# A change to a kernel

A Trainium2 kernel in raw Bass. Each change is traced through the code before it is run; then its result is given, and at the end why.

## The inputs

From the reference program:

~~~python
D_MODEL = 1024
BATCH = 1
SEQ = 256
DEPTH = 2
D_MLSTM = D_MODEL
N_MLSTM_HEADS = 4
MLSTM_HEAD_DIM = D_MLSTM // N_MLSTM_HEADS
D_CONV = D_MODEL
N_CONV_GROUPS = 8
D_MIX = D_MLSTM + D_CONV
D_IN_PROJ = 2 * D_MLSTM + 2 * D_CONV
MLSTM_CONV_K = 4
CONFORMER_CONV_K = 31
CHUNK = 128
D_FF = 4 * D_MODEL
N_ADA = 6
EPS = 1e-6
DEPTH_2 = 1
MEM_LEN = 256
RMS_EPS = 1e-6
NEG_INF = -1e30
FORCE = 1e6
POOL_WINDOWS = (2, 4, 8, 16)
POOL_GROUPS = len(POOL_WINDOWS)
POOL_GROUP_DIM = D_MODEL // 8
POOL_WIDTH = POOL_GROUPS * POOL_GROUP_DIM
NSA_HEADS = 16
NSA_KV_HEADS = 4
NSA_GROUP = NSA_HEADS // NSA_KV_HEADS
HEAD_DIM = 64
NSA_WIDTH = NSA_HEADS * HEAD_DIM
KV_WIDTH = NSA_KV_HEADS * HEAD_DIM
CMP_LEN = 32
CMP_STRIDE = 16
SEL_BLOCK = 64
N_SELECT = 16
WINDOW = 512
NSA_Q_BLOCK = 64
X_HEADS = 4
X_HEAD_DIM = 128
X_WIDTH = X_HEADS * X_HEAD_DIM
N_BUCKETS = 32
MAX_DISTANCE = 128
PEER_HEADS = 8
N_KEYS = 128
N_EXPERTS = N_KEYS * N_KEYS
PEER_QDIM = 256
PEER_HALF = PEER_QDIM // 2
def setup_inputs(seed=0):
    out = dict(first_inputs(seed))
    for name, value in second_inputs(seed + 1).items():
        if name != "x":
            out[name + "_2"] = value
    return out
def setup_inputs(seed=0):
    import zlib
    import numpy as np
    out = dict(_drawn_inputs(seed))
    spreads = {}
    factors = {'b_conv_m': 5.224,
     'g_mh': 3.716,
     'b_dw': 3.966,
     'g_cn': 2.967,
     'b_cn': 8.0,
     'pe_k_2': 64.0,
     'g_mem_2': 8.0,
     'g_ffn_2': 5.874,
     'rel_bias_2': 3.061,
     'pool_scale_2': 3.895}
    for name, (base, spread) in spreads.items():
        noise = np.random.default_rng([zlib.crc32(name.encode()), seed]).standard_normal(out[name].shape)
        drawn = base * np.exp(spread * noise) if base else spread * noise
        out[name] = __import__('jax').numpy.asarray(drawn.astype(out[name].dtype))
    for name, factor in factors.items():
        out[name] = (out[name] * factor).astype(out[name].dtype)
    return out
~~~

## The kernel

This version passes the check below. Parts that the changes do not touch are left out, as marked.

~~~python
from contextlib import ExitStack
import concourse.bass as bass
import numpy as np
from concourse import mybir
ALU = mybir.AluOpType
ACT = mybir.ActivationFunctionType
AX = mybir.AxisListType
F32 = mybir.dt.float32
U32 = mybir.dt.uint32
P = 128
T = 256
D = 1024
CT = D // P
DEPTH = 2
H = 4
DH = 256
# ... lines 17 to 29 left out
B_ADA, G_PRE_MIX, G_PRE_MLP, G_POST_MIX, G_POST_MLP = 0, 48, 56, 64, 72
B_CONV_M, G_MH, B_DW, G_CN, B_CN = 80, 88, 96, 104, 112
W_DW, W_CONV = 120, 368
NPC = 400
NH, G, R, HD = 16, 4, 4, 64
N_BUCKETS = 32
CMP_LEN, CMP_STRIDE = 32, 16
NCMP = (T - CMP_LEN) // CMP_STRIDE + 1
# ... lines 38 to 84 left out
def job_columns(a, name, l, j):
# ... lines 86 to 99 left out
    base = name.rstrip("0123456789")
    j = int(name[len(base):])
    if base in ("pool", "qx", "gm"):
        c = {"pool": 0, "qx": QX0, "gm": GM0}[base] + 256 * j
        return a["w_in_2"][0][:, c:c + 256]
    if base in ("memk", "memv"):
        c = 512 * (base == "memv") + 256 * j
        return a["w_mem_kv_2"][0][:, c:c + 256]
    if base in ("pool_out", "x_out"):
# ... lines 109 to 161 left out
def build_program(nc, a, out):
    ctx = ExitStack()
    with ctx:
        def sb(name, shape, dt=F32):
            return ctx.enter_context(nc.sbuf_tensor(name, shape, dt))
        ring = sb("ring", [P, RING, SLOT])
        xT = sb("xT", [P, CT, T])
        hT = sb("hT", [P, CT, T])
        tmp = sb("tmp", [P, CT, T])
        region = sb("region", [P, 32768])
        at = 0
        def cut(n):
            nonlocal at
            at += n
            return region[:, at - n:at]
# ... lines 177 to 208 left out
        bias = [piece(26624, 2048).rearrange("p (h t) -> p h t", h=NH), piece(28672, 4096).rearrange("p (h t) -> p h t", h=NH)]
        blk = tmp[:, :, :].rearrange("p c t -> p (c t)")[:, 0:1920].rearrange("p (m g c i) -> p m g c i", m=2, g=2, i=CMP_LEN)
        win = [tmp[:, 0:4, :], tmp[:, 4:8, :]]
# ... lines 212 to 217 left out
        g_ffn = tmp[:, 4:8, :].rearrange("p c t -> p (c t)")
# ... lines 219 to 224 left out
        cand = tmp[:, 0:2, :]
        g_fin = ring[:, 0, 0:D]
        y_acc, xy_acc, yg_acc, y_sq, yg_sq, xy = (tmp[:, k, :] for k in range(6))
        y_diag, x_diag = tmp[:, 6, :], tmp[:, 7, :]
        wvT = tmp[:, :, :]
        y = hT
        small = sb("small", [P, 3584])
        def small_piece(lo, n, rows=P):
            return small[0:rows, lo:lo + n]
        pc = sb("pc", [P, DEPTH, NPC])
        modc = sb("modc", [P, DEPTH, 48])
        mod_scale = sb("mod_scale", [P, DEPTH, 4, CT])
        mod_sum = sb("mod_sum", [P, DEPTH * ADA_TILES])
# ... lines 238 to 244 stand in the diff
        causal = sb("causal", [P, 2, T])
        wpg = small_piece(1504, 512).rearrange("p (g d) -> p g d", g=4)
        pick = small_piece(2048, 1024).rearrange("p (h q) -> p h q", h=CT)
# ... lines 248 to 257 stand in the diff
        ada_first = region[:, 0:16384].rearrange("p (j m d) -> p j m d", j=PAIRS, d=D)
        zrow = small_piece(3072, 256, H)
        rows = small_piece(1536, 512, H).rearrange("p (s t) -> p s t", s=2)
        rcol = sb("rcol", [P, 2, H])
        wlog = small_piece(0, 512).rearrange("p (s t) -> p s t", s=2)
        sT = small_piece(512, 512).rearrange("p (s t) -> p s t", s=2)
        en_b = small_piece(1024, 256)
        den = small_piece(1280, 256)
        pc2 = sb("pc2", [P, 20])
        pe_T = sb("pe_T", [P, 2, CMP_LEN])
        wgn = small_piece(0, 384).rearrange("p (k n) -> p k n", k=CT)
        bgate = small_piece(448, 96).rearrange("p (s n) -> p s n", s=2)
        has = sb("has", [P, 1])
        cmpc = small_piece(384, 60).rearrange("p (m g c) -> p m g c", m=2, g=2)
        cmp_rows = small_piece(3072, 256, 2 * NCMP)
        vc = small_piece(544, 256, NCMP).rearrange("p (g e) -> p g e", g=2)
        pcmp = small_piece(800, 120).rearrange("p (b r c) -> p b r c", b=2, r=R)
        pcmpT = small_piece(920, 512, NCMP).rearrange("p (r t) -> p r t", r=R)
        stat = small_piece(1432, 72).rearrange("p (b n m r) -> p b n m r", b=2, n=3, m=3)
        rc = piece(21504, 1024).rearrange("p (g t) -> p g t", g=4)
        mstat = sb("mstat", [P, 2, 2])
        warm = sb("warm", [P, 1])
        top_v = small_piece(0, 64).rearrange("p (c k) -> p c k", k=TOPK)
        top_i = small_piece(256, 64).bitcast(U32).rearrange("p (c k) -> p c k", k=TOPK)
        top_f = small_piece(512, 64).rearrange("p (c k) -> p c k", k=TOPK)
        best = small_piece(768, 32).rearrange("p (c k) -> p c k", k=TOPK)
        pos = small_piece(896, 32).bitcast(U32).rearrange("p (c k) -> p c k", k=TOPK)
        half = small_piece(1024, 64).bitcast(U32).rearrange("p (c k) -> p c k", c=2)
        half_f = small_piece(1280, 64).rearrange("p (c k) -> p c k", c=2)
        part = small_piece(1536, 64).rearrange("p (c k) -> p c k", c=2)
        ids = small_piece(1792, 256).bitcast(U32)
        gate = small_piece(2048, 256).rearrange("p (u k) -> p u k", k=TOPK)
        gsum = sb("gsum", [P, 2 * PH])
        dots = small_piece(2304, 256).rearrange("p (u k) -> p u k", k=TOPK)
        wgt = small_piece(2560, 256).rearrange("p (u k) -> p u k", k=TOPK)
        iota16 = sb("iota16", [P, TOPK])
        bias_dram = nc.dram_tensor("bias_dram", (P, NH, 512), F32, kind="Internal").ap()
        pj = [ctx.enter_context(nc.psum_tensor(f"pj{i}", [P, 2, T], F32)) for i in range(2)]
        st = ctx.enter_context(nc.psum_tensor("st", [P, CT, T], F32))
        ms = [ctx.enter_context(nc.psum_tensor(f"ms{i}", [P, 2, T], F32)) for i in range(2)]
        sems = {}
        def sem(name):
            if name not in sems:
                sems[name] = ctx.enter_context(nc.semaphore(name))
            return sems[name]
        ring_full = [sem(f"ring_full{i}") for i in range(RING)]
        jobs = weight_jobs()
        job_at = {j: n for n, j in enumerate(jobs)}
        full_at = []
        for n, j in enumerate(jobs):
# ... lines 308 to 315 left out
        for (g, s), names in zip(UNITS, FILL):
            for k, name in enumerate(names):
# ... lines 318 to 331 left out
        def _(sp):
            sp.dma_start(c_act, a["c"].partition_broadcast(P)).then_inc(sem("c_in"), 16)
            n = 0
            for what in EARLY:
                if what == "x":
                    sp.dma_start(xT[:, :, :], a["x_cols"]).then_inc(sem("x_in"), 16)
                elif what == "cols":
                    sp.dma_start(pc[:, :, :], a["cols"]).then_inc(sem("params_in"), 16)
                elif what == "ring":
                    sp.dma_start(ring[:, n, :], a["ring_w"][n]).then_inc(ring_full[n], 16)
                    n += 1
                else:
                    j = int(what[3:])
                    sp.dma_start(ada_first[:, j], a["ada_first"][j]).then_inc(sem(f"ada_first{j}"), 16)
            sp.dma_start(pc2[:, :], a["cols2"]).then_inc(sem("params2_in"), 16)
            sp.dma_start(pe_T[:, :, :], a["pe_cols"]).then_inc(sem("params2_in"), 16)
            def load_layer(l):
                if l:
                    sp.wait_ge(sem("head_done"), H * l)
                sp.dma_start(wqkv[:, :, :, :], a["wqkv"][l]).then_inc(sem("wqkv_in"), 16)
                sp.dma_start(wg[:, :, :], a["wg"][l]).then_inc(sem("wg_in"), 16)
                if l:
                    sp.wait_ge(sem("x_spread"), 2 * l)
# ... lines 355 to 361 stand in the diff
                    sp.dma_start(ring[:, n % RING, :], a["ring_w"][n]).then_inc(ring_full[n % RING], 16)
                if name == "w_in" and j == 3:
                    load_layer(l)
            sp.wait_ge(sem("slot_used"), len(jobs))
            sp.dma_start(g_fin, a["g_final_2"].partition_broadcast(P)).then_inc(sem("g_fin_in"), 16)
            sp.wait_ge(sem("u_used"), SLOTS)
            for n, (s, lo, hi) in enumerate(((0, 0, D), (1, 0, 512), (1, 512, D))):
                sp.wait_ge(sem("out_ready"), n + 1)
                sp.dma_start(out[0, P * s:P * s + P, lo:hi], h_tok[:, s, lo:hi]).then_inc(sem("out_done"), 16)
            sp.wait_ge(sem("out_done"), 48)
        @block.gpsimd
        def _(pool):
            nc.gpsimd.memset(ident[:, :], 0.0).then_inc(sem("pool_c"), 1)
# ... lines 375 to 380 stand in the diff
            nc.gpsimd.memset(zrow[:, :], 0.0).then_inc(sem("pool_c"), 1)
            pool.wait_ge(sem("pool_c"), 4)
            nc.gpsimd.affine_select(out=ident[:, :], in_=ident[:, :], compare_op=ALU.not_equal, fill=1.0, base=0,
# ... lines 384 to 395 stand in the diff
                           allow_small_or_imprecise_dtypes=True).then_inc(sem("pool_c"), 1)
            pool.wait_ge(sem(f"ada_first{PAIRS - 1}"), 16)
            for n in range((DEPTH * ADA_TILES - ADA_FIRST) // 2):
# ... lines 399 to 412 left out
            for s in range(2):
                n = P * (s + 1)
                src = bass.AP(tensor=bias_dram.tensor, offset=255 - P * s, ap=[[NH * 512 - 1, P], [512, NH], [1, n]])
                pool.dma_start(bias[s], src).then_inc(sem("toeplitz_in"), 16)
# ... lines 417 to 447 left out
        def _(pe):
# ... lines 449 to 464 left out
            def column_sums(tiles, at):
                for k, src in enumerate(tiles):
                    for s in range(2):
                        i = nc.tensor.matmul(ms[0][:, 0, at + 2 * k + s:at + 2 * k + s + WIDE], src[:, P * s:P * s + P], ones[:, 0:WIDE], start=True, stop=True)
# ... lines 469 to 505 left out
            pe.wait_ge(sem("consts"), 1)
            for c in range(CT):
                pe.wait_ge(sem("x_squared"), c + 1)
                i = nc.tensor.matmul(ms[1][:, 0, :], ones[:, :], tmp[:, c, :], start=(c == 0), stop=(c == CT - 1))
            i.then_inc(sem("x_summed"), 1)
            for s in range(2):
                for c in range(CT):
                    i = nc.tensor.matmul(ms[0][:, 0, CT * s + c:CT * s + c + WIDE], tmp[:, c, P * s:P * s + P], ones[:, 0:WIDE], start=True, stop=True)
            i.then_inc(sem("x_summed"), 1)
            def wide_tile(job, m, b):
                w = ring_slot(job).rearrange("p (k n) -> p k n", n=256)
                for k in range(CT):
                    i = nc.tensor.matmul(b[:, m, :], w[:, k, P * m:P * m + P], hT[:, k, :], start=(k == 0), stop=(k == CT - 1))
                if m == 1:
                    i.then_inc(sem("slot_used"), 1)
            def wide(name, l, js, first_wait=None):
                if first_wait is not None:
                    banks = [take_bank(), take_bank()]
                    ws = [ring_slot((name, l, j)).rearrange("p (k n) -> p k n", n=256) for j in js[:2]]
                    for k in range(CT):
                        pe.wait_ge(sem("h_ready"), first_wait + k + 1)
                        for w, b in zip(ws, banks):
                            for m in range(2):
                                i = nc.tensor.matmul(b[:, m, :], w[:, k, P * m:P * m + P], hT[:, k, :], start=(k == 0 and m == 0), stop=(k == CT - 1 and m == 1))
# ... lines 530 to 536 left out
            def wide_first(js):
                banks = [take_bank(), take_bank()]
                def step(n, k):
                    w = ring_slot(("w_in", 0, js[n])).rearrange("p (k n) -> p k n", n=256)
                    for m in range(2):
                        i = nc.tensor.matmul(banks[n][:, m, :], w[:, k, P * m:P * m + P], hT[:, k, :], start=(k == 0 and m == 0), stop=(k == CT - 1 and m == 1))
# ... lines 543 to 551 left out
            for l in range(DEPTH):
# ... lines 553 to 556 left out
                    wide("w_in", l, W_IN_ORDER[:10], 16 * l)
                def fold_gates(c):
                    if c == 0:
                        pe.wait_ge(sem("wg_in"), 48 * (l + 1))
# ... lines 561 to 567 stand in the diff
                drained = bank
                pe.wait_ge(sem("wqkv_in"), 16 * (l + 1))
                def heads_of(m, src, ready=None):
                    for h in range(H):
# ... lines 572 to 574 left out
                        for e in range(2):
                            for d in range(2):
                                i = nc.tensor.matmul(b[:, e, :], wqkv[:, m, 2 * h + d, P * e:P * e + P], src[:, 2 * h + d, :],
# ... lines 578 to 590 left out
                for n, j in enumerate(W_IN_ORDER[10:12]):
# ... lines 592 to 595 left out
                        fold_gates(4 * n + 2 * m + 1)
                if l:
                    wide_tile(("w_in", l, 4), 0, st[:, 0:2, :])
                heads_of(0, xc, "xc_ready")
# ... lines 600 to 616 stand in the diff
                    b = take_bank()
                    for n in range(2):
                        mem_half("memk1", n, b)
                else:
# ... lines 621 to 623 left out
                for s in range(2):
                    i = nc.tensor.transpose(ms[0][:, 0, H * s:H * s + H], lrow[:, 2, P * s:P * s + P], ident[0:H, 0:H])
                i.then_inc(sem("r_turned"), 1)
                for h in range(H):
                    hn = l * H + h
                    if h == 0:
# ... lines 630 to 636 stand in the diff
                        for d in range(2):
                            i = nc.tensor.matmul(ms[1][:, s, t0:T], kT[:, 2 * h + d, P * s:P * s + P], qT[:, 2 * h + d, t0:T],
                                                 start=(d == 0), stop=(d == 1))
                    i.then_inc(sem("scores_made"), 1)
# ... lines 641 to 649 left out
                    for e in range(2):
                        for s in range(2):
                            i = nc.tensor.matmul(st[:, 6 + e, P * s:T], vtok[:, s, DH * h + P * e:DH * h + P * e + P], sT[:, s, P * s:T],
# ... lines 653 to 656 left out
                for h in range(H):
                    if h == 3:
                        keep_awake(ms[1][:, 0, :], 2)
                    pe.wait_ge(sem("head_done"), l * H + h + 1)
# ... lines 661 to 670 stand in the diff
                    i = nc.tensor.matmul(st[:, 4 + c, :], ones[:, :], U[:, 16 + c, :], start=True, stop=True)
                    if c % 2:
                        i.then_inc(sem("gn_summed"), 1)
# ... lines 674 to 677 left out
                for h in range(H):
                    i = nc.tensor.matmul(st[:, h, :], pick[:, h, :], vwide[:, :], start=True, stop=True)
# ... lines 680 to 698 left out
                    i = nc.tensor.matmul(st[:, c - 4, :], ones[:, :], U[:, 16 + c, :], start=True, stop=True)
                    if c % 2:
                        i.then_inc(sem("gn_summed"), 1)
# ... lines 702 to 708 stand in the diff
                out_half(2, begun[2], 0)
                pe.wait_ge(sem("var_inverse"), 2 * l + 2)
                for c in range(CT):
                    i = nc.tensor.matmul(st[:, c, :], pick[:, c, :], vwide[:, :], start=True, stop=True)
# ... lines 713 to 724 left out
                for j in range(16):
                    w = ring_slot(("w_ff2", l, j)).rearrange("p (k n) -> p k n", n=P)
                    if l == 0 and j == 12:
                        pe.wait_ge(sem("mem_scaled"), 1)
                        for c in range(CT):
                            for s in range(2):
                                i = nc.tensor.transpose(st[:, c, P * s:P * s + P], memtok[:, s, P * c:P * c + P], ident[:, :])
# ... lines 732 to 747 left out
            def columns(name, src, by="proj_drained", k_tiles=CT, tiles=(0, 1), last=True):
                w = second_slot(name).rearrange("p (k n) -> p k n", k=k_tiles)
                b = take_bank(by)
                for n, m in enumerate(tiles):
                    for k in range(k_tiles):
                        i = nc.tensor.matmul(b[:, n, :], w[:, k, P * m:P * m + P], src[:, k, :], start=(k == 0), stop=(k == k_tiles - 1))
# ... lines 754 to 757 left out
            def tokens(name, src):
                w = second_slot(name).rearrange("p (k n) -> p k n", k=CT)
                b = take_bank()
                for n in range(2):
                    for k in range(CT):
                        i = nc.tensor.matmul(b[:, n, :], src[:, k, P * n:P * n + P], w[:, k, :], start=(k == 0), stop=(k == CT - 1))
                i.then_inc(sem("slot_used"), 1)
            firsts = [(second_slot(name).rearrange("p (k n) -> p k n", k=CT), take_bank()) for name in ("kcmp", "vcmp")]
            for k in range(CT):
                pe.wait_ge(sem("h_ready"), 4 * CT + k + 1)
                for w, b in firsts:
                    for m in range(2):
                        i = nc.tensor.matmul(b[:, m, :], w[:, k, P * m:P * m + P], hT[:, k, :], start=(k == 0 and m == 0), stop=(k == CT - 1 and m == 1))
                    if k == CT - 1:
                        i.then_inc(sem("slot_used"), 1)
            for j in range(4):
                w = second_slot(f"q{j}").rearrange("p (k r n) -> p k r n", k=CT, r=2)
                b = take_bank()
                for r in range(2):
                    for k in range(CT):
                        i = nc.tensor.matmul(b[:, r, :], w[:, k, r, :], hT[:, k, :], start=(k == 0), stop=(k == CT - 1))
                i.then_inc(sem("slot_used"), 1)
            columns("ksel", hT)
            tokens("vsel", hT)
            columns("kwin", hT)
            tokens("vwin", hT)
# ... lines 784 to 792 left out
            for m in range(2):
                for k in range(CT):
                    i = nc.tensor.matmul(pair[0][:, m, :], w[:, k, P * m:P * m + P], hT[:, k, :], start=(k == 0), stop=(k == CT - 1))
                    if m and k == CT - 1:
                        i.then_inc(sem("slot_used"), 1)
                    i = nc.tensor.matmul(pair[1][:, 0, 48 * m:48 * m + 48], hT[:, k, P * m:P * m + P], wgn[:, k, :], start=(k == 0), stop=(k == CT - 1))
                if m == 0:
                    pe.wait_ge(sem("cmp_kept"), 1)
                    for n in range(2):
                        t = nc.tensor.transpose(ms[1][:, 0, 32 * n:32 * n + 2 * NCMP], cmp_rows[:, P * n:P * n + P], ident[0:2 * NCMP, 0:2 * NCMP])
# ... lines 803 to 873 left out
            def fill(name):
# ... lines 875 to 986 left out
        def _(act):
            steps = 0
            def link(i):
                nonlocal steps
                steps += 1
                i.then_inc(sem("act_step"), 1)
                act.wait_ge(sem("act_step"), steps)
# ... lines 994 to 997 left out
            def std_x():
# ... lines 999 to 1001 left out
                nc.scalar.activation(x_inv, x_pos, ACT.Sqrt, bias=eps_col[:, 0:1], scale=1.0 / D).then_inc(sem("x_std"), 1)
            def norm_pair(n):
                act.wait_ge(sem("sums_kept"), n + 1)
                nc.scalar.activation(y_inv, y_sum, ACT.Sqrt, bias=eps_col[:, 0:1], scale=1.0 / D).then_inc(sem("y_std"), 1)
                act.wait_ge(sem("y_inv_ready"), n + 1)
                for s in range(2):
                    i = nc.scalar.activation(y_diag[:, P * s:P * s + P], ident[:, :], ACT.Copy, scale=y_inv[:, s:s + 1])
# ... lines 1009 to 1013 left out
            for c in range(CT):
                nc.scalar.activation(tmp[:, c, :], xT[:, c, :], ACT.Square).then_inc(sem("x_squared"), 1)
            act.wait_ge(sem("consts"), 1)
            nc.scalar.activation(gsum[:, 0:1], eps_col[:, :], ACT.Sqrt)
            act.wait_ge(sem("x_summed"), 1)
            nc.scalar.activation(x_rstd, ms[1][:, 0, :], ACT.Sqrt, bias=eps_col[:, 0:1], scale=1.0 / D).then_inc(sem("x_std"), 1)
# ... lines 1020 to 1032 left out
            def finish_h(l, shift):
                nonlocal h_tiles
                for c in range(CT):
                    h_tiles += 1
                    act.wait_ge(sem("h_scaled"), h_tiles)
                    nc.scalar.activation(hT[:, c, :], hT[:, c, :], ACT.Identity, bias=modc[:, l, shift + c:shift + c + 1]).then_inc(sem("h_ready"), 1)
            def drain_y(l, which, c, job, other=None):
# ... lines 1040 to 1042 left out
                src = (other or pj[bank % 2])[:, 0, :]
                nc.scalar.activation(y[:, c, :], src, ACT.Copy, scale=mod_scale[:, l, which, c:c + 1]).then_inc(sem("y_kept"), 1)
                if c > 1:
                    act.wait_ge(sem("y_summed"), CT * n + c)
                nc.scalar.activation(y_sq if c else y_acc, src, ACT.Square).then_inc(sem("proj_drained"), 1)
# ... lines 1048 to 1056 left out
            for l in range(DEPTH):
                finish_h(l, 0)
                if l == 0:
                    nc.scalar.activation(gsum[:, 0:1], eps_col[:, :], ACT.Sigmoid)
# ... lines 1061 to 1067 left out
                for h in range(H):
                    act.wait_ge(sem("conv_m_ready"), H * l + h + 1)
                    nc.scalar.activation(xc[:, 2 * h:2 * h + 2, :], xc[:, 2 * h:2 * h + 2, :], ACT.Silu).then_inc(sem("xc_ready"), 1)
                    if h == 1:
                        drain_u(l, W_IN_ORDER[11:12])
                        act.wait_ge(sem("wvg_made"), l + 1)
                        nc.scalar.copy(wvg, ms[0][:, 0, 0:64]).then_inc(sem("wvg_kept"), 1)
                    if h:
                        drain(qT[:, 2 * h - 2:2 * h, :], ACT.Copy)
                drain(qT[:, 6:8, :], ACT.Copy)
# ... lines 1078 to 1084 stand in the diff
                link(nc.scalar.activation(fgr[:, 1, :], fgr[:, 0, :], ACT.Abs))
                link(nc.scalar.activation(fgr[:, 1, :], fgr[:, 1, :], ACT.Exp, scale=-1.0))
                nc.scalar.activation(fgr[:, 2, :], fgr[:, 1, :], ACT.Ln, bias=ones[0:H, 0:1]).then_inc(sem("softplus"), 1)
                drain_u(l, [4], st[:, 0:2, :] if l else None)
                act.wait_ge(sem("m_ready"), l + 1)
                nc.scalar.activation(rows[:, 1, :], lrow[:, 1, :], ACT.Exp, scale=-1.0).then_inc(sem("rows_ready"), 1)
# ... lines 1091 to 1094 left out
                for h in range(H):
# ... lines 1096 to 1103 left out
                    if h < 3:
                        drain_u(l, [5 + h])
                        nc.scalar.activation(gsum[:, 0:1], eps_col[:, :], ACT.Exp)
                for h in range(H):
# ... lines 1108 to 1121 stand in the diff
                    nc.scalar.activation(U[:, 16 + c, :], U[:, 16 + c, :], ACT.Silu, bias=pc[:, l, B_CN + c:B_CN + c + 1],
                                         scale=pc[:, l, G_CN + c:G_CN + c + 1]).then_inc(sem("mix_ready"), 1)
                for c in range(CT):
                    if c == 0:
# ... lines 1126 to 1138 left out
                for c in range(CT):
                    drain_y(l, 3, c, ("w_ff2", l, 2 * c + 1))
                    if l == 0 and c == 3:
# ... lines 1142 to 1144 left out
                        nc.scalar.activation(mstat[:, 1, :], mstat[:, 0, :], ACT.Sqrt, bias=eps_col[:, 0:1], scale=1.0 / D).then_inc(sem("mem_std"), 1)
                    if l == 0 and c == 5:
                        act.wait_ge(sem("mem_turned"), 1)
                        act.wait_ge(sem("params2_in"), 32)
                        for m in range(CT):
                            i = nc.scalar.activation(memT[:, m, :], st[:, m, :], ACT.Copy, scale=pc2[:, G_MEM2 + m:G_MEM2 + m + 1])
# ... lines 1151 to 1155 left out
            def drain2(dst, name, func=ACT.Copy, shape=None):
                nonlocal bank
                act.wait_ge(sem("slot_used"), job_at[(name, 2, 0)] + 1)
                src = pj[bank_of()][:, :, :]
                if shape:
                    src = src.rearrange("p a t -> p (a t)")
                bank += 1
                return nc.scalar.activation(dst, src, func).then_inc(sem("proj_drained"), 1)
# ... lines 1164 to 1191 left out
            def keep_fill(name):
# ... lines 1193 to 1196 left out
                elif name == "mix":
                    for m in range(2):
                        act.wait_ge(sem("mixed"), m + 1)
                        for k in range(2):
                            c = 2 * m + k
                            i = nc.scalar.activation(poolT[:, c, :], pj[bank_of()][:, k, :], ACT.Copy, scale=pc2[:, POOL_SC2 + c:POOL_SC2 + c + 1])
# ... lines 1203 to 1288 left out
            def diagonals(g):
                first, size = GROUPS[g]
                act.wait_ge(sem("wgt_ready"), g + 1)
                for m in range(first, first + size):
# ... lines 1293 to 1295 left out
                    nc.scalar.activation(diag[:, m % NDIAG, :], ident[:, :], ACT.Copy, scale=wgt[:, u, k:k + 1]).then_inc(sem("diag_ready"), 1)
            for s in range(2):
                act.wait_ge(sem("acc_made"), s + 1)
                link(nc.scalar.activation(h_tok[:, s, :], acc[:, s, :], ACT.Square, accum_out=mstat[:, 0, s:s + 1]))
                nc.scalar.activation(mstat[:, 1, s:s + 1], mstat[:, 0, s:s + 1], ACT.Sqrt, bias=eps_col[:, 0:1], scale=1.0 / D).then_inc(sem("row_std"), 1)
                if s:
                    gate_exp(0)
                for hf in range(2):
                    act.wait_ge(sem("tok_turned"), 2 * s + hf + 1)
                    nc.scalar.copy(hT[:, 4 * hf:4 * hf + 4, P * s:P * s + P], pj[bank_of()][:, :, :].rearrange("p a t -> p (a t)").rearrange("p (c t) -> p c t", t=P)).then_inc(sem("hp_ready"), 1)
# ... lines 1306 to 1319 left out
            def final_std(s):
                act.wait_ge(sem("v_used"), (2 * PH - 1 + s) * TOPK)
                link(nc.scalar.activation(h_tok[:, s, :], acc[:, s, :], ACT.Square, accum_out=mstat[:, 0, s:s + 1]))
                nc.scalar.activation(mstat[:, 1, s:s + 1], mstat[:, 0, s:s + 1], ACT.Sqrt, bias=eps_col[:, 0:1], scale=1.0 / D).then_inc(sem("row_std"), 1)
# ... lines 1324 to 1346 left out
            nc.scalar.activation(mstat[:, 1, 1:2], mstat[:, 0, 1:2], ACT.Sqrt, bias=mstat[:, 1, 0:1], scale=1.0 / D).then_inc(sem("row_std"), 1)
        @block.vector
        def _(dve):
# ... lines 1350 to 1356 left out
            def link(i):
                dve.wait_ge(sem("dve_step"), count(i))
# ... lines 1359 to 1425 left out
            def tap(l, dst, src, taps, w, bias, back, tiles, signal=None):
                for c in tiles:
                    wc = col(l, w, (taps - 1 - back) * CT + c)
                    if back == 0:
                        i = nc.vector.tensor_scalar(dst[:, c, :], src[:, c, :], wc, col(l, bias, c), ALU.mult, ALU.add)
                    else:
                        dve.wait_ge(sem("dve_step"), last[c])
                        i = nc.vector.scalar_tensor_tensor(dst[:, c, back:T], src[:, c, 0:T - back], wc, dst[:, c, back:T], ALU.mult, ALU.add)
# ... lines 1434 to 1449 left out
            def ada_tile(w, at=None):
                nonlocal ada_at
                at = ada_at if at is None else at
                nc.vector.tensor_tensor_reduce(w, w, c_act, 1.0, 0.0, ALU.mult, ALU.add, mod_sum[:, at:at + 1]).then_inc(sem("ada_used"), 1)
# ... lines 1454 to 1458 left out
            def first_h(c):
# ... lines 1460 to 1462 left out
                nc.vector.scalar_tensor_tensor(hT[:, c, :], xT[:, c, :], mod_scale[:, 0, 0, c:c + 1], x_rstd, ALU.mult, ALU.mult).then_inc(sem("h_scaled"), 1)
# ... lines 1464 to 1475 left out
            def modulation(l, first, last_col, kinds):
                dve.wait_ge(sem("ada_used"), ADA_TILES * l + last_col)
                link(nc.vector.tensor_tensor(modc[:, l, first:last_col], mod_sum[:, ADA_TILES * l + first:ADA_TILES * l + last_col], pc[:, l, B_ADA + first:B_ADA + last_col], ALU.add))
                for n in kinds:
                    src, g, one = ((8, G_PRE_MIX, 1.0), (32, G_PRE_MLP, 1.0), (16, G_POST_MIX, 0.0), (40, G_POST_MLP, 0.0))[n]
                    i = nc.vector.scalar_tensor_tensor(mod_scale[:, l, n, :], modc[:, l, src:src + 8], one, pc[:, l, g:g + 8], ALU.add, ALU.mult)
# ... lines 1482 to 1494 left out
                first_h(c)
            dve.wait_ge(sem("x_summed"), 2)
            invs += 1
# ... lines 1498 to 1504 stand in the diff
                long_conv(l, 2)
                short_conv(l)
                long_conv(l, 3)
                if l == 0:
                    ada_chunks(2)
# ... lines 1510 to 1516 stand in the diff
                dve.wait_ge(sem("rcol_kept"), l + 1)
                for h in range(H):
                    hn = l * H + h
# ... lines 1520 to 1525 left out
                    for s in range(2):
                        i = nc.vector.scalar_tensor_tensor(sT[:, s, P * s:T], ms[1][:, s, P * s:T], DH ** -0.5, wlog[:, s, P * s:T], ALU.mult, ALU.mult)
# ... lines 1528 to 1535 left out
                    nc.vector.tensor_tensor(tmp[:, 2 * h:2 * h + 2, :], st[:, 6:8, :], den[:, :].unsqueeze(1).broadcast_to([P, 2, T]), ALU.mult).then_inc(sem("head_done"), 1)
                if l == 0:
                    modulation(0, 16, 24, (2,))
                for h in range(H):
                    dve.wait_ge(sem("hm_summed"), H * l + (2 if h < 2 else 4))
                    for e in range(2):
                        i = nc.vector.scalar_tensor_tensor(tmp[:, 2 * h + e, :], st[:, h, :], -1.0 / DH, tmp[:, 2 * h + e, :], ALU.mult, ALU.add)
                    i.then_inc(sem("hm_centred"), 1)
                dve.wait_ge(sem("var_std"), 2 * l + 1)
                nc.vector.reciprocal(vrow, vrow).then_inc(sem("var_inverse"), 1)
                dve.wait_ge(sem("hm_spread"), l + 1)
                def times_z(b):
                    dve.wait_ge(sem("dve_step"), scaled[b])
                    nc.vector.tensor_tensor(U[:, 8 + 2 * b:10 + 2 * b, :], tmp[:, 2 * b:2 * b + 2, :], U[:, 8 + 2 * b:10 + 2 * b, :],
                                            ALU.mult).then_inc(sem("mlstm_ready"), 1)
                scaled = []
                for b in range(4):
                    for c in (2 * b, 2 * b + 1):
                        i = nc.vector.scalar_tensor_tensor(tmp[:, c, :], tmp[:, c, :], col(l, G_MH, c), st[:, c // 2, :], ALU.mult, ALU.mult)
# ... lines 1555 to 1563 left out
                dve.wait_ge(sem("var_std"), 2 * l + 2)
                nc.vector.reciprocal(vrow, vrow).then_inc(sem("var_inverse"), 1)
# ... lines 1566 to 1586 left out
            for m in range(2):
                for g in range(2):
                    for hf in range(2):
                        src = cmpT[:, m, g, 16 * hf:16 * hf + 16 * NCMP].rearrange("p (c i) -> p c i", i=16)
                        i = nc.vector.tensor_tensor(blk[:, m, g, :, 16 * hf:16 * hf + 16], src,
# ... lines 1592 to 1597 left out
            def merge(job, tiles, branch, how):
# ... lines 1599 to 1601 left out
                src = pj[b][:, :, :]
                g = gm[:, CT * branch + tiles:CT * branch + tiles + 2, :]
                dst = merged[:, tiles:tiles + 2, :]
                if how == "first":
                    i = nc.vector.tensor_tensor(dst, src, g, ALU.mult)
                    return i.then_inc(sem("merge_drained"), 1)
                link(nc.vector.tensor_tensor(g, src, g, ALU.mult))
# ... lines 1609 to 1652 left out
            def pool_windows():
# ... lines 1654 to 1656 left out
                src = poolT
                for k in range(4):
# ... lines 1659 to 1661 left out
                    src = dst
# ... lines 1663 to 1803 left out
~~~

## The check

Each version is built for the chip and then run in the instruction-level simulator with its race detector on. The run must end, and the outputs must be finite and agree with the reference within bounds. A version can fail by a data race, a semaphore race, a deadlock, NaN or inf, wrong values, a read of memory that it has not written, or a refusal by the build. The simulator fills memory that was never written with NaN and refuses most reads of bytes that still belong to an earlier tile. The race detector takes semaphore waits and drains, with what follows from them, as order. Queue order serves between TensorE's matmuls and transposes, except in the row-tile case below; on another engine it does not order a compute instruction's write after an earlier compute instruction's read, whatever the distance. It also counts as data races, when nothing orders them, two engines on one PSUM bank and 32-partition quadrant, reads included; two matmuls from different row tiles of one tiling mode into one bank and quadrant; and two Pool instructions in which different Q7 cores both read or both write the same 16 partitions, the cores being counted from each operand's start partition. A wait on an engine's compute instruction covers its earlier compute instructions. Most reads of SBUF or PSUM bytes last written under another tensor's name are refused, padding included.

## Change 1, to the kernel above

~~~diff
--- before.py
+++ after.py
@@ -238,7 +238,7 @@
         wg = sb("wg", [P, 6, H * 2 * H])
         wvg = small_piece(1024, 2 * H * 2 * H)
         x_rstd = small_piece(512, T)
-        bg = sb("bg", [2 * H, 1])
+        bg = sb("bg", [P, 1])
         ident = sb("ident", [P, P])
         ones = sb("ones", [P, P])
         eps_col = sb("eps_col", [P, 1])
@@ -248,10 +248,11 @@
         sums = sb("sums", [P, 16])
         x_sum, y_sum, xy_sum, yg_sum = (sums[:, 2 * k:2 * k + 2] for k in range(4))
         y_inv, x_inv, t_sum, x_pos = (sums[:, 2 * k:2 * k + 2] for k in range(4, 8))
-        gates = small_piece(3328, 256, 2 * H)
+        gates = small_piece(3328, 256)
         vwide = sb("vwide", [P, T])
-        vrow = vwide[0:CT, :]
+        vrow = vwide[0:64, :]
         to_row = sb("to_row", [P, CT, CT])
+        fold = to_row[:, CT - 1, :]
         grow = wqkv.rearrange("p m c e -> p (m c e)")[0:H, 0:7 * T].rearrange("p (n t) -> p n t", t=T)
         fgr = grow[:, 0:3, :]
         lrow = grow[:, 3:7, :]
@@ -355,7 +356,7 @@
                 else:
                     sp.wait_ge(sem("x_summed"), 2)
                 sp.dma_start(wvT, a["wvT"][l].rearrange("p (c d) -> p c d", d=DH)).then_inc(sem("wg_in"), 16)
-                sp.dma_start(bg[:, :], a["b_gates"][l].rearrange("(g o) -> g o", o=1)).then_inc(sem("wg_in"), 16)
+                sp.dma_start(bg[0:2 * H, :], a["b_gates"][l].rearrange("(g o) -> g o", o=1)).then_inc(sem("wg_in"), 16)
             for n, (name, l, j) in enumerate(jobs):
                 if n >= RING:
                     sp.wait_ge(sem("slot_used"), n - RING + 1)
@@ -375,6 +376,7 @@
             nc.gpsimd.memset(causal[:, :, :], 0.0).then_inc(sem("pool_c"), 1)
             nc.gpsimd.memset(pick[:, :, :], 0.0).then_inc(sem("pool_c"), 1)
             nc.gpsimd.memset(to_row[:, :, :], 0.0)
+            nc.gpsimd.memset(bg[:, :], 0.0)
             nc.gpsimd.memset(ones[:, :], 1.0)
             nc.gpsimd.memset(vwide[:, :], 0.0)
             nc.gpsimd.memset(eps_col[:, :], EPS)
@@ -384,12 +386,19 @@
                                     pattern=[[-1, P]], channel_multiplier=1)
             nc.gpsimd.affine_select(out=causal[:, :, :], in_=causal[:, :, :], compare_op=ALU.is_ge, fill=NEG, base=0,
                                     pattern=[[-P, 2], [1, T]], channel_multiplier=-1)
-            nc.gpsimd.affine_select(out=to_row[:, :, :], in_=to_row[:, :, :], compare_op=ALU.not_equal, fill=1.0, base=0,
-                                    pattern=[[1, CT], [-1, CT]], channel_multiplier=0)
-            nc.gpsimd.affine_select(out=pick[:, :, :], in_=pick[:, :, :], compare_op=ALU.not_equal, fill=1.0, base=0,
-                                    pattern=[[-1, CT], [0, P]], channel_multiplier=1).then_inc(sem("consts"), 1)
+            nc.gpsimd.affine_select(out=to_row[:, 0:CT - 1, :], in_=to_row[:, 0:CT - 1, :], compare_op=ALU.not_equal, fill=1.0, base=0,
+                                    pattern=[[1, CT - 1], [-1, CT]], channel_multiplier=0)
+            for n, at in enumerate((0, 40, 80, 120)):
+                pool.wait_ge(sem("pool_c"), 4 + n)
+                nc.gpsimd.affine_select(out=fold[:, :], in_=fold[:, :], compare_op=ALU.not_equal, fill=1.0, base=-at,
+                                        pattern=[[-1, 2 * H]], channel_multiplier=1).then_inc(sem("pool_c"), 1)
+            for q in range(2):
+                own = pick[:, :, :].rearrange("p (r q) t -> p q r t", q=2)[:, q]
+                i = nc.gpsimd.affine_select(out=own, in_=own, compare_op=ALU.not_equal, fill=1.0, base=-32 * q,
+                                            pattern=[[-1, CT // 2], [0, P]], channel_multiplier=1)
+            i.then_inc(sem("consts"), 1)
             nc.gpsimd.memset(has[:, :], 1.0).then_inc(sem("pool_c"), 1)
-            pool.wait_ge(sem("pool_c"), 5)
+            pool.wait_ge(sem("pool_c"), 9)
             nc.gpsimd.affine_select(out=has[:, :], in_=has[:, :], compare_op=ALU.is_ge, fill=0.0, base=-(CMP_LEN - 1),
                                     pattern=[[0, 1]], channel_multiplier=1)
             nc.gpsimd.iota(iota16[:, :], pattern=[[1, TOPK]], base=0, channel_multiplier=0,
@@ -561,7 +570,7 @@
                         pe.wait_ge(sem("x_sum_kept"), 1)
                     h, d = divmod(c, 2)
                     for e in range(2):
-                        i = nc.tensor.matmul(ms[0][:, 0, 8 * c:8 * c + 8], wvT[:, 2 * h + e, P * d:P * d + P], wg[:, 4 + e, 8 * h:8 * h + 8],
+                        i = nc.tensor.matmul(ms[0][:, 0, 32 * d + 8 * h:32 * d + 8 * h + 8], wvT[:, 2 * h + e, P * d:P * d + P], wg[:, 4 + e, 8 * h:8 * h + 8],
                                              start=(e == 0), stop=(e == 1))
                     if c == 2 * H - 1:
                         i.then_inc(sem("wvg_made"), 1)
@@ -600,17 +609,17 @@
                 heads_of(1, xc)
                 pe.wait_ge(sem("proj_drained"), bank)
                 pe.wait_ge(sem("wvg_kept"), l + 1)
-                n = 0
                 for m, src in enumerate((U, qT, kT)):
                     for e in range(2):
                         for h in range(H):
-                            c = 2 * h + e
-                            w = wg[:, 2 * (m - 1) + e, 8 * h:8 * h + 8] if m else wvg[:, 8 * c:8 * c + 8]
-                            i = nc.tensor.matmul(ms[0][0:2 * H, 0, :], w, src[:, c, :], start=(n == 0), stop=(n == 23))
-                            n += 1
+                            w = wg[:, 2 * (m - 1) + e, :] if m else wvg[:, 32 * e:32 * e + 32]
+                            i = nc.tensor.matmul(ms[0][32 * h:32 * h + 32, 0, :], w, src[:, 2 * h + e, :],
+                                                 start=(m == 0 and e == 0), stop=(m == 2 and e == 1))
                 i.then_inc(sem("gates_made"), 1)
                 pe.wait_ge(sem("gates_kept"), l + 1)
-                nc.tensor.matmul(ms[0][0:H, 1, :], ident[0:2 * H, H:2 * H], gates[:, :], start=True, stop=True).then_inc(sem("fg_moved"), 1)
+                for n in (1, 0):
+                    i = nc.tensor.matmul(ms[0][0:H, n, :], fold[:, H * n:H * n + H], gates[:, :], start=True, stop=True)
+                i.then_inc(sem("fg_moved"), 1)
                 if l:
                     take_bank(other=True)
                     wide_tile(("w_in", l, 4), 1, st[:, 0:2, :])
@@ -630,7 +639,7 @@
                         pe.wait_ge(sem("rcol_kept"), l + 1)
                     else:
                         pe.wait_ge(sem("head_done"), hn)
-                    nc.tensor.matmul(ms[0][:, :, :].rearrange("p a t -> p (a t)"), pick[0:H, h, :],
+                    nc.tensor.matmul(ms[0][:, :, :].rearrange("p a t -> p (a t)"), pick[0:H, 2 * h, :],
                                      rows[:, :, :].rearrange("p a t -> p (a t)"), start=True, stop=True).then_inc(sem("rows_spread"), 1)
                     for s in range(2):
                         t0 = P * s
@@ -661,10 +670,16 @@
                     for e in range(2):
                         i = nc.tensor.matmul(st[:, h, :], ones[:, :], tmp[:, 2 * h + e, :], start=(e == 0), stop=(e == 1))
                     i.then_inc(sem("hm_summed"), 1)
-                for c in range(CT):
-                    if c % 2 == 0:
-                        pe.wait_ge(sem("hm_squared"), H * l + c // 2 + 1)
-                    i = nc.tensor.matmul(ms[0][0:CT, 0, :], to_row[:, c // 2, :], hT[:, c, :], start=(c == 0), stop=(c == CT - 1))
+                def to_rows(r):
+                    return to_row[:, :, :].rearrange("p r c -> p (r c)")[:, CT * r:CT * r + 32]
+                for r in range(H // 2):
+                    for e in range(2):
+                        for q in range(2):
+                            h = 2 * r + q
+                            if e == 0:
+                                pe.wait_ge(sem("hm_squared"), H * l + h + 1)
+                            i = nc.tensor.matmul(ms[0][32 * q:32 * q + 32, 0, :], to_rows(r), hT[:, 2 * h + e, :],
+                                                 start=(r == 0 and e == 0), stop=(r == H // 2 - 1 and e == 1))
                 i.then_inc(sem("var_made"), 1)
                 pe.wait_ge(sem("conv_ready"), 4 * (l + 1))
                 for c in range(4):
@@ -702,7 +717,8 @@
                 for c in range(CT):
                     if c % 2 == 0:
                         pe.wait_ge(sem("gn_squared"), 4 * l + c // 2 + 1)
-                    i = nc.tensor.matmul(ms[0][0:CT, 0, :], to_row[:, c, :], tmp[:, c, :], start=(c == 0), stop=(c == CT - 1))
+                    q = c % 2
+                    i = nc.tensor.matmul(ms[0][32 * q:32 * q + 32, 0, :], to_rows(c // 2), tmp[:, c, :], start=(c < 2), stop=(c >= CT - 2))
                 i.then_inc(sem("var_made"), 1)
                 take_bank(other=True)
                 begun.append(ms[1])
@@ -1078,7 +1094,7 @@
                 for h in range(H):
                     drain(kT[:, 2 * h:2 * h + 2, :], ACT.Copy)
                 act.wait_ge(sem("gates_made"), l + 1)
-                nc.scalar.activation(gates[:, :], ms[0][0:2 * H, 0, :], ACT.Identity, bias=bg[:, 0:1]).then_inc(sem("gates_kept"), 1)
+                nc.scalar.activation(gates[:, :], ms[0][:, 0, :], ACT.Identity, bias=bg[:, 0:1]).then_inc(sem("gates_kept"), 1)
                 act.wait_ge(sem("qkv_made"), 12 * (l + 1))
                 act.wait_ge(sem("fg_moved"), l + 1)
                 link(nc.scalar.activation(fgr[:, 0, :], ms[0][0:H, 1, :], ACT.Copy))
@@ -1108,14 +1124,14 @@
                     act.wait_ge(sem("hm_centred"), H * l + h + 1)
                     nc.scalar.activation(hT[:, 2 * h:2 * h + 2, :], tmp[:, 2 * h:2 * h + 2, :], ACT.Square).then_inc(sem("hm_squared"), 1)
                 act.wait_ge(sem("var_made"), 2 * l + 1)
-                nc.scalar.activation(vrow, ms[0][0:CT, 0, :], ACT.Sqrt, bias=eps_col[0:CT, 0:1], scale=1.0 / DH).then_inc(sem("var_std"), 1)
+                nc.scalar.activation(vrow, ms[0][0:64, 0, :], ACT.Sqrt, bias=eps_col[0:64, 0:1], scale=1.0 / DH).then_inc(sem("var_std"), 1)
                 if l:
                     drain(vx[:, :, 0:256], ACT.Copy, job=("memv0", 2, 0))
                 for b in range(4):
                     act.wait_ge(sem("gn_centred"), 4 * l + b + 1)
                     nc.scalar.activation(tmp[:, 2 * b:2 * b + 2, :], U[:, 16 + 2 * b:18 + 2 * b, :], ACT.Square).then_inc(sem("gn_squared"), 1)
                 act.wait_ge(sem("var_made"), 2 * l + 2)
-                nc.scalar.activation(vrow, ms[0][0:CT, 0, :], ACT.Sqrt, bias=eps_col[0:CT, 0:1], scale=1.0 / P).then_inc(sem("var_std"), 1)
+                nc.scalar.activation(vrow, ms[0][0:64, 0, :], ACT.Sqrt, bias=eps_col[0:64, 0:1], scale=1.0 / P).then_inc(sem("var_std"), 1)
                 for c in range(CT):
                     if c % 2 == 0:
                         act.wait_ge(sem("gn_scaled"), 4 * l + c // 2 + 1)
@@ -1498,7 +1514,7 @@
             link_to(nc.vector.tensor_reduce(x_sum, ms[0][:, 0, 0:2 * CT].rearrange("p (s c) -> p s c", c=CT), AX.X, ALU.add), "x_sum_kept", invs)
             dve.wait_ge(sem("consts"), 1)
             dve.sem_inc(sem("mod_kept"), 1)
-            dve.wait_ge(sem("pool_c"), 6)
+            dve.wait_ge(sem("pool_c"), 10)
             for l in range(DEPTH):
                 long_conv(l, 0)
                 long_conv(l, 1)
@@ -1510,7 +1526,7 @@
                 dve.wait_ge(sem("softplus"), l + 1)
                 link(nc.vector.scalar_tensor_tensor(lrow[:, 0, :], fgr[:, 0, :], 0.0, fgr[:, 2, :], ALU.min, ALU.subtract))
                 link(nc.vector.tensor_tensor_scan(lrow[:, 3, :], lrow[:, 0, :], zrow[:, :], 0.0, ALU.add, ALU.add))
-                link(nc.vector.tensor_tensor(lrow[:, 2, :], gates[0:H, :], lrow[:, 3, :], ALU.subtract))
+                link(nc.vector.tensor_tensor(lrow[:, 2, :], ms[0][0:H, 0, :], lrow[:, 3, :], ALU.subtract))
                 link(nc.vector.tensor_tensor_scan(lrow[:, 0, :], lrow[:, 2, :], zrow[:, :], 0.0, ALU.max, ALU.add))
                 nc.vector.tensor_scalar(rows[:, 0, :], lrow[:, 0, :], -1.0, None, ALU.mult)
                 nc.vector.tensor_tensor(lrow[:, 1, :], lrow[:, 3, :], lrow[:, 0, :], ALU.add).then_inc(sem("m_ready"), 1)
~~~

### Trace

1. The hunks in order.
- `bg` grows from `[2 * H, 1]` to `[P, 1]`.
- `gates` takes all 128 partitions of `small` 3328..3583. `vrow` becomes rows 0..63 of `vwide`. `fold` names row 7 of `to_row`.
- The SP load of the gate bias writes `bg[0:2 * H, :]`.
- Pool gains a memset of `bg`. `to_row` keeps seven identity rows, and four selects build `fold`, each raising `pool_c`. `pick` is built in two selects, and the `has` wait goes from 5 to 9.
- `fold_gates` permutes its columns in `ms[0]`.
- The gate matmuls write four 32-row blocks of `ms[0]`, then two matmuls through `fold` write `ms[0][0:H, n, :]`.
- The row spread uses `pick[0:H, 2 * h, :]`.
- Both variance sums write 32-row blocks at partitions 0 and 32.
- ACT reads wider PSUM slices for gates and variances.
- DVE waits for `pool_c` 10 and reads the input gate from `ms[0][0:H, 0, :]`.

2. Do the `pool_c` values still match? The memsets of `ident`, `causal`, `pick` and `zrow` give 4. The loop waits 4, 5, 6, 7 and leaves 5, 6, 7, 8. `has` makes 9, its wait is 9, and `iota16` makes 10, the value DVE awaits. Each in-place select on `fold` therefore follows the previous one, and the first follows the `to_row` memset, which precedes the `zrow` memset in Pool order. All increments come from one engine, so no other increment can meet a wait early. Waits on `pool_c` in the left-out lines cannot be seen.

3. What does `fold` hold? Its select tests `p - at - j` for j = 0..7, so ones lie at p = at + j. For at = 0 these are partitions 0..7; for 40, 40..47; for 120, 120..127. Columns 0..3 therefore sum input gates over four blocks, and columns 4..7 sum forget gates. The `to_row` select covers rows 0..6 only, so the two regions are disjoint.

4. Do the gate rows land there? `w` has 32 columns, `wg[:, 2 * (m - 1) + e, :]` or `wvg[:, 32 * e:32 * e + 32]`, each with eight columns per head at 8h. Head h writes partitions 32h..32h+31, so its own weights fall at 32h + 8h = 40h: 0, 40, 80, 120. The cross-head rows are computed but dropped by zeros in `fold`. For `wvg`, column `32 * d + 8 * h` holds tile c = 2h + d, and `src[:, 2 * h + e, :]` uses d = e. The last trip, h = 3 and d = 1, ends at 32 + 24 + 8 = 64, the width ACT copies. This agrees.

5. Can four open accumulations share the bank of `ms[0]`? Each has `start=(m == 0 and e == 0)`. The Trainium skill's PSUM page says a first matmul clears one bank over the quadrants it writes, and that groups in different quadrants of a bank are independent. Blocks 0, 32, 64, 96 are four quadrants. Every group has one start, at m = 0, e = 0, four middle adds, and a stop at m = 2, e = 1. All operands span K = 128, so there is one row tile. Start 96 with M = 32 is a legal column tile by the TensorE page.

6. Is the bias added once? `bg` is zero except rows 0..7, and `fold` picks exactly those rows of block 0. Could the DMA into `bg` race with the Pool memset? For l = 0 SP first does `sp.wait_ge(sem("x_summed"), 2)`; PE signals that only after `pe.wait_ge(sem("consts"), 1)`, and the select carrying `consts` follows the memset on Pool. The order is complete. For l = 1 the DMA comes after `head_done` 4, which follows ACT's use of `bg` in layer 0 through `gates_kept`, `fg_moved` and the later chain.

7. Are all bytes of `gates` and its source written? The four blocks fill 128 partitions by 256 columns of `ms[0][:, 0, :]`; ACT writes all of `gates`; PE then waits `gates_kept` before reading it and before overwriting `ms[0]`. Among the printed pieces nothing else occupies `small` 3328..3583; `zrow` and `cmp_rows` stop at 3328. Some definitions are left out.

8. The fold matmuls run n = 1, then 0. Both have `start=True`, so the second clears bits but not the data in `ms[0][0:H, 1, :]`, and nothing accumulates afterwards. `fg_moved` rides on the last and covers both. ACT reads the forget half after `fg_moved`.

9. Does DVE's new PSUM read collide? DVE waits `softplus`, which follows ACT's linked copy out of `ms[0]`, so both the PE write and the ACT read are finished. ACT next drains `st`, another tensor. PE next writes `st` and banks from `take_bank`; the next printed write to `ms[0]` is the transpose of `lrow[:, 2, ...]`. That transpose reads what this very DVE instruction produces. Its wait lies in left-out lines, as does the `else` branch before it; nothing printed writes `ms[0]` in between. The instruction has one PSUM input, at partition 0, and an SBUF input at partition 0, which is legal.

10. `pick` has ones at p = 32q + r for index 2r + q. The two selects touch alternate indices. The row spread uses index 2h, with q = 0 and p = h, inside `0:H`; h = 3 uses index 6.

11. The variance weights: `to_rows(r)` takes flat columns 8r..8r+31. At r = 0 ones sit at 0, 9, 18, 27; at r = 3 at 3, 12, 21, 30, ending at flat 56, just before `fold`. Does partition 32q + r collect only its own head? Its first-eight column is one only at that r, so yes. With h = 2r + q, h = 3 gives r = 1, q = 1, row 33, and `pick[:, 3, :]` selects row 33. In the second use, c = 7 gives row 35, again matched. Starts occur once per quadrant: r = 0, e = 0, or c < 2.

12. Could the stray rows make NaN? They are sums of squares or zeros; `Sqrt` adds EPS first, so the least value is 0.001 and its reciprocal is 1000. Zeros in `pick` remove them. Rows 64..127 of `vwide` remain the memset zeros. ACT's `ms[0][0:64, 0, :]` is fully written by the two blocks. The squared-tile waits run h = 0, 1, 2, 3 with values `H * l + h + 1`, each before the first use of that head.

13. Does the wider footprint on `ms[0]` expose an older reader? Earlier readers of the bank, the `wvg` copy and DVE's row-spread reads, already span every partition; PE waits `wvg_kept` for the former and `head_done` for the latter. Between the two variance uses, `var_made` and `var_std` carry ACT's read, and the later `pick` spread awaits `var_inverse`. The step closes on those waits.

14. No fault follows from the printed lines. The riskiest new access is DVE's read of `ms[0][0:H, 0, :]`; `dve.wait_ge(sem("softplus"), l + 1)` closes its producer side, and the data dependence of the `lrow` transpose should close its other side. What remains is a use of `small`, `to_row` or `pool_c` in left-out lines. The forecast is a pass.

Verdict before the run: it passes the check (chance of passing: 85 in 100).

### Result

The version passed the check. It also gave the right result on a Trainium2 chip.

## Why change 1 passed

A near version failed with a data race:

~~~text
RaceCondition: Single-core race (core 0)
READ(to_row) without proper synchronization with prior op WRITE(to_row) which is Pool instruction #18, but this READ is only synchronized with Pool instructions through #13.
Prior Instruction I-417 :  PL TensorScalarAffineSelect out=[dt.float32@to_row_set+56:[[64, 64], [1, 8]]] in=[R[Pool_val_1065353216_418], dt.float32@to_row_set+56:[[64, 64], [1, 8]]] base=0 pattern=[[-1, 8]] channel_multiplier=1 compare_op=AluOpType.not_equal fill_value=nan 
[cut]
~~~

From that version to this one (the hunks that bear on the fault; 3 others are left out):

~~~diff
--- before.py
+++ after.py
@@ -249,9 +249,9 @@
         x_sum, y_sum, xy_sum, yg_sum = (sums[:, 2 * k:2 * k + 2] for k in range(4))
         y_inv, x_inv, t_sum, x_pos = (sums[:, 2 * k:2 * k + 2] for k in range(4, 8))
-        gates = small_piece(3328, 256, 64)
+        gates = small_piece(3328, 256)
         vwide = sb("vwide", [P, T])
         vrow = vwide[0:64, :]
         to_row = sb("to_row", [P, CT, CT])
-        fold = to_row[0:64, CT - 1, :]
+        fold = to_row[:, CT - 1, :]
         grow = wqkv.rearrange("p m c e -> p (m c e)")[0:H, 0:7 * T].rearrange("p (n t) -> p n t", t=T)
         fgr = grow[:, 0:3, :]
@@ -389,7 +389,8 @@
             nc.gpsimd.affine_select(out=to_row[:, 0:CT - 1, :], in_=to_row[:, 0:CT - 1, :], compare_op=ALU.not_equal, fill=1.0, base=0,
                                     pattern=[[1, CT - 1], [-1, CT]], channel_multiplier=0)
-            for at in (0, 16, 40, 56):
+            for n, at in enumerate((0, 40, 80, 120)):
+                pool.wait_ge(sem("pool_c"), 4 + n)
                 nc.gpsimd.affine_select(out=fold[:, :], in_=fold[:, :], compare_op=ALU.not_equal, fill=1.0, base=-at,
-                                        pattern=[[-1, 2 * H]], channel_multiplier=1)
+                                        pattern=[[-1, 2 * H]], channel_multiplier=1).then_inc(sem("pool_c"), 1)
             for q in range(2):
                 own = pick[:, :, :].rearrange("p (r q) t -> p q r t", q=2)[:, q]
@@ -398,5 +399,5 @@
             i.then_inc(sem("consts"), 1)
             nc.gpsimd.memset(has[:, :], 1.0).then_inc(sem("pool_c"), 1)
-            pool.wait_ge(sem("pool_c"), 5)
+            pool.wait_ge(sem("pool_c"), 9)
             nc.gpsimd.affine_select(out=has[:, :], in_=has[:, :], compare_op=ALU.is_ge, fill=0.0, base=-(CMP_LEN - 1),
                                     pattern=[[0, 1]], channel_multiplier=1)
@@ -1515,5 +1515,5 @@
             dve.wait_ge(sem("consts"), 1)
             dve.sem_inc(sem("mod_kept"), 1)
-            dve.wait_ge(sem("pool_c"), 6)
+            dve.wait_ge(sem("pool_c"), 10)
             for l in range(DEPTH):
                 long_conv(l, 0)
~~~

The place most easily broken is the in-place build of `fold`. Four selects each read and rewrite the same eight columns, so each depends on the one before it. Inside the loop `pool.wait_ge(sem("pool_c"), 4 + n)` waits for 4, 5, 6, 7, and each select ends with `.then_inc(sem("pool_c"), 1)`, so trips 1 to 3 wait for the previous select's completion.

The near version looped `for at in (0, 16, 40, 56)` with neither line. Its message names the write: `to_row_set+56:[[64, 64], [1, 8]]` with `base=0` is row 7 of `to_row` (7 × 8 = 56), 64 partitions, the select for `at` 0. The reader is cut off; likely it is the second select, since it is synchronized with Pool only through #13, and PE's `consts` wait would cover #18.

The deciding rule is the checker's, shown by the message: a Pool instruction's place in the queue did not order the later read. The GPSIMD page states stale reads for partitions written by a different core; here every select has the same start partition, so the chip risk of the near version is unclear (not run on a chip).

The four new increments move two later counts: `has` waits for 9 and DVE for 10 (4 + 4 + 1 + 1).

The trace in hindsight. Step 2 decided it: it traced the waits 4, 5, 6, 7, the counts 9 and 10, and that each `fold` select follows the previous one, which is exactly the near version's gap. Step 14 nevertheless named DVE's read of `ms[0][0:H, 0, :]` as riskiest.

Step 13 is incomplete rather than wrong: the `wvg` copy that it names does span every partition, and the row-spread reads are in left-out lines, but its list omits ACT's copy of `ms[0][0:H, 1, :]` and DVE's read of `ms[0][0:H, 0, :]`, which cover H = 4 partitions. That costs nothing here, as no order rested on it. Step 9 is false for layer 0 where it says that ACT next drains `st`: `drain_u(l, [4], st[:, 0:2, :] if l else None)` passes `st` only when `l` is not 0.

Steps 9 and 14 lean on left-out lines for the wait before the `lrow` transpose, step 7 leaves open whether left-out lines hold other `small` pieces, and step 2 whether they hold other `pool_c` waits. For this version, the pass settles those doubts for the simulator, and the correct chip result agrees.

To carry over. When a change builds a constant by several in-place Pool selects over the same bytes, check that each is ordered after the one before, by a wait on a semaphore that covers it or by an explicit drain, and recount every later wait on that semaphore.
